# A change to a kernel

A Trainium2 kernel in Tile for eight cores. Each change is traced through the code before it is run; then its result is given, and at the end why.

## The inputs

From the reference program:

~~~python
D_MODEL = 2048
BATCH = 1
SEQ = 256
DEPTH = 1
PLE_DIM = 256
D_FF = 5632
CONV_WIDTH = D_MODEL
SC_KERNEL = 3
SSD_HEADS = 32
SSD_HEAD_DIM = 64
SSD_WIDTH = SSD_HEADS * SSD_HEAD_DIM
SSD_STATE = 128
SSD_GROUPS = 4
SSD_CONV = 4
CHUNK = 128
SSD_BC = SSD_GROUPS * SSD_STATE
SSD_XBC = SSD_WIDTH + 2 * SSD_BC
MIX_WIDTH = CONV_WIDTH + SSD_WIDTH
IN_COLS = 3 * CONV_WIDTH + SSD_WIDTH + SSD_XBC + SSD_HEADS
EPS = 1e-6
kernel_name = 'hymba_shortconv_ssd_macaron_ple'
_first_inputs = setup_float32
_narrow_inputs = setup_float32
~~~

The reference program's inputs, by name, type and shape, before any split over the cores:

~~~text
x: bfloat16 [1, 256, 2048]
p: bfloat16 [1, 1, 256, 256]
ffn1_norm: bfloat16 [1, 2048]
ffn1_w_in: bfloat16 [1, 2048, 11264]
ffn1_w_out: bfloat16 [1, 5632, 2048]
mix_norm: bfloat16 [1, 2048]
mix_w_in: bfloat16 [1, 2048, 11296]
sc_conv_w: bfloat16 [1, 3, 2048]
ssd_conv_w: bfloat16 [1, 4, 3072]
ssd_conv_b: bfloat16 [1, 3072]
ssd_dt_bias: bfloat16 [1, 32]
ssd_a_log: bfloat16 [1, 32]
ssd_d: bfloat16 [1, 32]
ssd_norm: bfloat16 [1, 2048]
mix_w_out: bfloat16 [1, 4096, 2048]
ffn2_norm: bfloat16 [1, 2048]
ffn2_w_in: bfloat16 [1, 2048, 11264]
ffn2_w_out: bfloat16 [1, 5632, 2048]
ple_norm: bfloat16 [1, 2048]
ple_w_gate: bfloat16 [1, 2048, 2048]
ple_w_proj: bfloat16 [1, 256, 2048]
final_norm: bfloat16 [2048]
~~~

## The kernel

This version passes the check below.

~~~python
import numpy as np
import ml_dtypes
from concourse import mybir, bass
BF = mybir.dt.bfloat16
F32 = mybir.dt.float32
ALU = mybir.AluOpType
ACTF = mybir.ActivationFunctionType
AX = mybir.AxisListType
ALL = ("core_a", "core_b", "hbm")
RG = [list(range(8))]
EPS = 1e-6
D = 2048
FF = 5632
FS = FF // 8
T = 128
def input_shard_spec():
    return {
        "ffn1_w_out": (None, ALL, None),
        "ffn2_w_out": (None, ALL, None),
        "ple_w_gate": (None, None, ALL),
        "ple_w_proj": (None, None, ALL),
        "mix_norm": (None, ALL),
        "ffn2_norm": (None, ALL),
        "ple_norm": (None, ALL),
        "final_norm": (ALL,),
        "sc_conv_w": (None, None, ALL),
        "ssd_dt_bias": (None, ALL),
        "ssd_a_log": (None, ALL),
        "ssd_d": (None, ALL),
        "ssd_norm": (None, ALL),
    }
def kernel(tc, ins, outs):
    nc = tc.nc
    out = outs[0]
    V, S, G, PE, SP = nc.vector, nc.scalar, nc.gpsimd, nc.tensor, nc.sync
    pid = SP.partition_id()
    pidg = G.partition_id()
    grp = pid // 2
    grpg = pidg // 2
    ident_d = nc.inline_tensor(np.eye(128, dtype=ml_dtypes.bfloat16), name="identd")
    tri_d = nc.inline_tensor(np.triu(np.ones((128, 128))).astype(ml_dtypes.bfloat16), name="trid")
    pm = np.zeros((8, 8), np.float32)
    for r in range(8):
        pm[r, r // 2 * 2] = pm[r, r // 2 * 2 + 1] = 1.0
    pm_d = nc.inline_tensor(pm, name="pairmaskd")
    from contextlib import ExitStack
    with ExitStack() as es:
        cp = es.enter_context(tc.sbuf_pool(name="const", bufs=1))
        wp = es.enter_context(tc.sbuf_pool(name="wts", bufs=1))
        ap_ = es.enter_context(tc.sbuf_pool(name="act", bufs=1))
        sp = es.enter_context(tc.sbuf_pool(name="slots", bufs=22))
        t1 = es.enter_context(tc.sbuf_pool(name="tmp1", bufs=1))
        rp = es.enter_context(tc.sbuf_pool(name="rp", bufs=8))
        rph = es.enter_context(tc.sbuf_pool(name="rph", bufs=8))
        rpf = es.enter_context(tc.sbuf_pool(name="rpf", bufs=2))
        xp = es.enter_context(tc.sbuf_pool(name="xch", bufs=3))
        hb = es.enter_context(tc.sbuf_pool(name="halves", bufs=2))
        tp = es.enter_context(tc.sbuf_pool(name="tmp", bufs=2))
        mmp = es.enter_context(tc.psum_pool(name="mm", bufs=6))
        smp = es.enter_context(tc.psum_pool(name="sm", bufs=2))
        def slot(shape):
            t = sp.tile([128, 2048], BF, name="slot")
            n = int(np.prod(shape))
            v = t[:, 0:n]
            if len(shape) == 2:
                v = v.rearrange("p (a b) -> p a b", a=shape[0])
            elif len(shape) == 3:
                v = v.rearrange("p (a b c) -> p a b c", a=shape[0], b=shape[1])
            return v
        pend = []
        credit = [22]
        def pump(n=0):
            credit[0] += n
            while pend and credit[0] > 0:
                credit[0] -= 1
                pend.pop(0)()
        def mmt():
            return mmp.tile([128, 512], F32, name="mm")
        def smt(dt=F32):
            return smp.tile([128, 512 if dt == F32 else 1024], dt, name="sm")
        xin = [slot([D]) for _ in range(2)]
        credit[0] -= 2
        xTt = [slot([8, 256]) for _ in range(2)]
        credit[0] -= 2
        ident = cp.tile([128, 128], BF, name="ident")
        S.dma_start(out=ident[:], in_=ident_d[:])
        nwr = cp.tile([16, 128], BF, name="nwr")
        S.dma_start(out=nwr[:], in_=ins["ffn1_norm"][0].rearrange("(k p) -> k p", p=128))
        man = tc.manual_schedule()
        man.__enter__()
        for q in range(4):
            SP.dma_start(out=xin[0][:, q * 512:(q + 1) * 512], in_=ins["x"][0, 0:T, q * 512:(q + 1) * 512])
            S.dma_start(out=xin[1][:, q * 512:(q + 1) * 512], in_=ins["x"][0, T:2 * T, q * 512:(q + 1) * 512])
        identf = cp.tile([128, 128], F32, name="identf")
        tri = cp.tile([128, 128], BF, name="tri")
        xown = ap_.tile([128, 2, 256], BF, name="xown")
        pin = ap_.tile([128, 2, 256], BF, name="pin")
        mw = ins["mix_w_in"]
        mwk = mw[0].rearrange("(k p) c -> p k c", p=128)
        wA = {}
        wdt = wp.tile([128, 16, 4], BF, name="wdt")
        wpp = wp.tile([128, 2, 256], BF, name="wpp")
        def small():
            credit[0] += 1
            SP.dma_start(out=xown[:], in_=ins["x"][0, :, bass.ds(pid * 256, 256)].rearrange("(h t) c -> t h c", t=T))
            SP.dma_start(out=tri[:], in_=tri_d[:])
            SP.dma_start(out=wdt[:], in_=mwk[:, :, bass.ds(pid * 4 + 11264, 4)])
            SP.dma_start(out=wpp[:], in_=ins["ple_w_proj"][0].rearrange("(k p) c -> p k c", p=128))
            SP.dma_start(out=pin[:], in_=ins["p"][0, 0].rearrange("(h t) c -> t h c", t=T))
        def load_in(f, w):
            src = w[0].rearrange("(k p) (s c) -> p k s c", p=128, s=2)
            wi = [[], []]
            wA[f] = wi
            def l1(i):
                t = slot([2, 2, 384])
                wi[0].append(t)
                kn = 2 if f == 1 else 1
                for k in range(0, 2, kn):
                    for s in range(2):
                        SP.dma_start(out=t[:, k:k + kn, s, :], in_=src[:, 2 * i + k:2 * i + k + kn, s, bass.ds(pid * FS, 384)])
            def l2(i):
                n = 3 if i < 5 else 1
                t = slot([3, 640])
                wi[1].append(t)
                kn = n if f == 1 else 1
                for k in range(0, n, kn):
                    ks = slice(3 * i + k, 3 * i + k + kn)
                    SP.dma_start(out=t[:, k:k + kn, 0:320], in_=src[:, ks, 0, bass.ds(pid * FS + 384, 320)])
                    SP.dma_start(out=t[:, k:k + kn, 384:640], in_=src[:, ks, 1, bass.ds(pid * FS + 384, 256)])
                SP.dma_start(out=t[:, 0:n, 320:384], in_=src[:, 3 * i:3 * i + n, 1, bass.ds(pid * FS + 640, 64)])
            pend.extend([lambda i=i: l1(i) for i in range(8)] + ([small] if f == 1 else []) + [lambda i=i: l2(i) for i in range(6)])
        wO = {}
        def load_out(f, w):
            wo = []
            wO[f] = wo
            def l(k):
                t = slot([D])
                wo.append(t)
                r0 = k * 128 if k < 5 else FS - 128
                cut = [0, 1024, 2048] if f == 1 else [0, 384, 768, 1152, 1536, 1792, 2048]
                for q in range(len(cut) - 1):
                    c = slice(cut[q], cut[q + 1])
                    SP.dma_start(out=t[:, c], in_=w[0, r0:r0 + 128, c])
            pend.extend([lambda k=k: l(k) for k in range(6)])
        load_in(1, ins["ffn1_w_in"])
        pump()
        load_out(1, ins["ffn1_w_out"])
        pump()
        mhalf = cp.tile([128, 1], F32, name="mhalf")
        G.memset(mhalf[:], -0.5)
        ones = cp.tile([128, 128], BF, name="ones")
        G.memset(ones[:], 1.0)
        onesf = cp.tile([128, 128], F32, name="onesf")
        G.memset(onesf[:], 1.0)
        ubuf = ap_.tile([128, 4, 3 + 256], BF, name="ubuf")
        G.memset(ubuf[:, :, 0:3], 0.0)
        vbuf = ap_.tile([128, 2, 2 + 256], BF, name="vbuf")
        G.memset(vbuf[:, :, 0:2], 0.0)
        aneg = cp.tile([128, 4], F32, name="aneg")
        hid5 = [ap_.tile([128, T], BF, name=f"hid5_{h}") for h in range(2)]
        V.tensor_copy(identf[:], ident[:])
        def rstd_col(ms, name):
            r = ap_.tile([128, 1], F32, name=name)
            G.tensor_tensor(out=r[:], in0=ms, in1=mhalf[:], op=ALU.pow)
            return r
        def bdiag(r):
            dg = tp.tile([128, 128], F32, name="dg")
            V.tensor_scalar(out=dg[:], in0=identf[:], scalar1=r[:], scalar2=None, op0=ALU.mult)
            return dg
        def bcast(r, dst, ps=None, dg=None):
            dg = dg or bdiag(r)
            first = ps is None
            if first:
                ps = smt()[:, 0:128]
            PE.matmul(ps, onesf[:], dg[:], start=first, stop=True, skip_group_check=True)
            V.tensor_copy(dst, ps)
        def mk(n, shape, dt, pool, name):
            return [pool.tile([128, 8] + shape, dt, name=name) for _ in range(n)]
        class Box:
            pass
        def bufs(pool_r, pool_h, n_extra):
            b = Box()
            b.r8 = [mk(2, [T], BF, pool_r, "r8") for _ in range(2)]
            b.hT = [mk(2, [T], BF, pool_h, "hT") for _ in range(2)]
            b.ss = [ap_.tile([128, 8], F32, name=f"ssa{n_extra}{h}") for h in range(2)]
            return b
        def allof(b):
            return [t[:] for h in range(2) for t in (b.r8[h] + b.hT[h] + [b.ss[h]])]
        def send_g(cc, sem, dst, src, pat):
            n = cc.remote_dma_broadcast_einops(dst, src, remote_sem=sem, repeat=pat)
            cc.wait_inc(sem, n, acquire=[dst])
        def send_x(cc, sem, dst, src):
            n = cc.remote_dma_broadcast_einops(dst, src, remote_sem=sem, rearrange="R p S t -> S p R t")
            cc.wait_inc(sem, n, acquire=[dst])
        def op_start():
            return [[None, None], [None, None]]
        def op_mm(st, a, w, rhs, lo, hi, nk, by_bank=False):
            if lo == 0:
                st[a] = [mmt(), mmt()]
            for k, s in ([(k, s) for k in range(lo, hi) for s in range(8)] if not by_bank else
                         [(k, s + 4 * g_) for g_ in range(2) for k in range(lo, hi) for s in range(4)]):
                if True:
                    ps = st[a][s // 4]
                    PE.matmul(ps[:, (s % 4) * T:(s % 4 + 1) * T], w[k][:, (2 * s + a) * 128:(2 * s + a + 1) * 128], rhs(k),
                              start=(k == 0 and s % 4 == 0), stop=(k == nk - 1), skip_group_check=True)
        def op_send(st, a, cc, b, h):
            part = xp.tile([128, 8, T], BF, name="part")
            V.tensor_copy(part[:, 0:4, :].rearrange("p s t -> p (s t)"), st[a][0][:])
            S.copy(part[:, 4:8, :].rearrange("p s t -> p (s t)"), st[a][1][:])
            send_x(cc, b.sx[h][a], b.r8[h][a][:], part[:])
        def rs_piece(cc, b, h, a, ph, on_pe=False):
            scale, hprev, hnew, snw, hpn, hnn, nwn = ph
            hs = slice(h * T, (h + 1) * T)
            if a == 0:
                b.sq = tp.tile([128, 2, T], BF, name="sq")
            if on_pe:
                ps = smt()
                for r in range(8):
                    PE.matmul(ps[:, 0:T], ident[:], b.r8[h][a][:, r, :], start=(r == 0), stop=(r == 7))
                sm = ps[:, 0:T]
            else:
                sm_ = tp.tile([128, T], F32, name="rsum")
                V.tensor_reduce(out=sm_[:], in_=b.r8[h][a][:].rearrange("p r t -> p t r"), op=ALU.add, axis=AX.X)
                sm = sm_[:]
            pay = hb.tile([128, T], BF, name="pay")
            V.scalar_tensor_tensor(out=pay[:], in0=sm, scalar=snw[:, a:a + 1], in1=hpn[:, a, hs], op0=ALU.mult, op1=ALU.add)
            send_g(cc, b.sh[h][a], b.hT[h][a][:], pay[:], "R p t -> S p R t")
            V.scalar_tensor_tensor(out=hnew[:, a, hs], in0=sm, scalar=scale, in1=hprev[:, a, hs], op0=ALU.mult, op1=ALU.add)
            S.activation(out=b.sq[:, a, :], in_=hnew[:, a, hs], func=ACTF.Square)
            if hnn is not None:
                S.activation(out=hnn[:, a, hs], in_=hnew[:, a, hs], func=ACTF.Copy, scale=nwn[:, a:a + 1])
        def ss_send(cc, b, h):
            ps = smt()
            for a in range(2):
                PE.matmul(ps[:, 0:1], b.sq[:, a, :], ones[:, 0:1], start=(a == 0), stop=(a == 1))
            ssl = tp.tile([128, 1], F32, name="ssl")
            V.tensor_scalar(out=ssl[:], in0=ps[:, 0:1], scalar1=1.0 / D, scalar2=EPS / 8, op0=ALU.mult, op1=ALU.add)
            send_g(cc, b.s1[h], b.ss[h][:], ssl[:], "R p f -> S p (R f)")
        def ss_get(b, h, name):
            ss = tp.tile([128, 1], F32, name="sst")
            V.tensor_reduce(out=ss[:], in_=b.ss[h][:], op=ALU.add, axis=AX.X)
            return rstd_col(ss[:], name)
        def hk(b, h):
            return [(2 * r + a, b.hT[h][a][:, r, :]) for a in range(2) for r in range(8)]
        def sems_of(cc, b, it):
            b.sx = [[next(it), next(it)] for _ in range(2)]
            b.sh = [[next(it), next(it)] for _ in range(2)]
            b.s1 = [next(it), next(it)]
        def swig(psg, psu, rs, hid, P, N):
            g1 = tp.tile([128, 256], F32, name="g1")
            u1 = tp.tile([128, 256], F32, name="u1")
            sg = tp.tile([128, 256], F32, name="sg")
            V.tensor_mul(g1[0:P, 0:N], psg, rs[0:P, :])
            S.activation(out=sg[0:P, 0:N], in_=g1[0:P, 0:N], func=ACTF.Silu)
            V.tensor_mul(u1[0:P, 0:N], psu, rs[128 - P:128, :] if P < 128 else rs)
            V.tensor_mul(hid, sg[0:P, 0:N], u1[0:P, 0:N])
        def win(f, k, j, s):
            wi = wA[f]
            if j < 3:
                return wi[0][k // 2][:, k % 2, s, j * 128:(j + 1) * 128]
            c = 256 if j == 5 else s * 384 + (j - 3) * 128
            return wi[1][k // 3][:, k % 3, c:c + 128]
        hid1 = [ap_.tile([128, 256], BF, name=f"hid1_{j}") for j in range(6)]
        def in_mm(us, k, ju):
            for i, j in enumerate(ju):
                for s in range(1 if j == 5 else 2):
                    PE.matmul(us[i][:, s * 256:(s + 1) * 256], win(1, k, j, s), xTt[k // 8][:, k % 8, :],
                              start=(k == 0 and s == 0), stop=(k == 15), skip_group_check=True)
        def in_ev(us, ju):
            for i, j in enumerate(ju):
                if j == 5:
                    swig(us[i][0:64, 0:256], us[i][64:128, 0:256], rs1[:], hid1[5][64:128, :], 64, 256)
                else:
                    swig(us[i][:, 0:256], us[i][:, 256:512], rs1[:], hid1[j][:], 128, 256)
        G.memset(hid1[5][0:64, :], 0.0)
        for h in range(2):
            G.memset(hid5[h][0:64, :], 0.0)
        junk = t1.tile([128, 512], BF, name="junk")
        ss4 = t1.tile([128, 2, 5], F32, name="ss4")
        G.memset(ss4[:, :, 4], EPS)
        rows = cp.tile([12, 512], BF, name="rows")
        cols = cp.tile([128, 4, 12], F32, name="cols")
        cwx, cbx = cols[:, :, 0:4], cols[:, :, 4]
        scw = cols[:, 0:2, 5:8]
        nwm, nw2, nwp, nws = (cols[:, 0:2, 8 + i] for i in range(4))
        G.dma_start(out=rows[5:8, 0:256], in_=ins["sc_conv_w"][0])
        for i, nm in enumerate(("mix_norm", "ffn2_norm", "ple_norm", "ssd_norm")):
            G.dma_start(out=rows[8 + i:9 + i, 0:256], in_=ins[nm][0:1, :])
        convs = []
        def rvec(name, src, n):
            b = cp.tile([128, n], BF, name=name + "b")
            f = cp.tile([128, n], F32, name=name + "f")
            G.dma_start(out=b[:], in_=src.unsqueeze(0).to_broadcast([128, n]))
            convs.append((f, b))
            return f
        dtb = rvec("dtb", ins["ssd_dt_bias"][0], 4)
        alog = rvec("alog", ins["ssd_a_log"][0], 4)
        for c, n, off in ((0, 256, pidg * 256), (256, 128, grpg * 128 + 2048), (384, 128, grpg * 128 + 2560)):
            G.dma_start(out=rows[0:4, c:c + n], in_=ins["ssd_conv_w"][0, :, bass.ds(off, n)])
            G.dma_start(out=rows[4:5, c:c + n], in_=ins["ssd_conv_b"][0:1, bass.ds(off, n)])
        dskb = cp.tile([128, 2], BF, name="dskb")
        dsk = cp.tile([128, 2], F32, name="dsk")
        dsrc = ins["ssd_d"][0].rearrange("(q j) -> j q", j=2)
        for j in range(2):
            G.dma_start(out=dskb[64 * j:64 * j + 64, :], in_=dsrc[j:j + 1, :].to_broadcast([64, 2]))
        convs.append((dsk, dskb))
        pmask = cp.tile([128, 8], F32, name="pmask")
        G.dma_start(out=pmask[:], in_=pm_d[bass.ds(pidg, 1), :].to_broadcast([128, 8]))
        nwf = rvec("nwf", ins["final_norm"][:], 256)
        nw1 = cp.tile([128, 16], F32, name="nw1")
        wps = mmt()
        for _ in range(6):
            PE.matmul(wps[:], ones[:], ones[:].unsqueeze(1).to_broadcast([128, 4, 128]), start=True, stop=True)
        ps = smt(BF)
        PE.transpose(ps[:, 0:16], nwr[:], ident[0:16, 0:16])
        V.tensor_copy(nw1[:], ps[:, 0:16])
        def xtr(k):
            ps = smt(BF) if k % 2 else mmp.tile([128, 1024], BF, name="mm")
            for h in range(2):
                PE.transpose(ps[:, h * T:(h + 1) * T], xin[h][:, k * 128:(k + 1) * 128], ident[:])
            o = xTt[k // 8][:, k % 8, :]
            if k % 2 == 0:
                V.tensor_scalar(out=o, in0=ps[:, 0:256], scalar1=nw1[:, k:k + 1], scalar2=None, op0=ALU.mult)
            else:
                S.activation(out=o, in_=ps[:, 0:256], func=ACTF.Copy, scale=nw1[:, k:k + 1])
        us = [mmt() for _ in range(3)]
        for k in range(8):
            xtr(k)
        for k in range(16):
            if k + 8 < 16:
                xtr(k + 8)
            in_mm(us, k, (0, 1, 2))
        for h in range(2):
            for q in range(4):
                S.activation(out=junk[:], in_=xin[h][:, q * 512:(q + 1) * 512], func=ACTF.Square, scale=D ** -0.5, accum_out=ss4[:, h, q:q + 1])
        pump(2)
        rs1 = ap_.tile([128, 256], F32, name="rs1")
        rr = []
        for h in range(2):
            ss = tp.tile([128, 1], F32, name="ssx")
            V.tensor_reduce(out=ss[:], in_=ss4[:, h, :], op=ALU.add, axis=AX.X)
            rr.append(rstd_col(ss[:], f"rstdx{h}"))
        U = {}
        def lu(u, offs, i):
            t = slot([8, 256])
            U.setdefault(u, []).append(t)
            n = 256 // len(offs)
            kn = {"c": 1, "x": 2, "b": 2}.get(u, 4)
            for q in range(8 // kn):
                ks = slice(i * 8 + q * kn, i * 8 + (q + 1) * kn)
                for s, off in enumerate(offs):
                    SP.dma_start(out=t[:, q * kn:(q + 1) * kn, s * n:(s + 1) * n], in_=mwk[:, ks, bass.ds(off, n)])
        for u, offs in (("bc", (grp * 128 + 10240, grp * 128 + 10752)), ("xs", (pid * 256 + 8192,)), ("z", (pid * 256 + 6144,)),
                        ("c", (pid * 256 + 2048,)), ("x", (pid * 256 + 4096,)), ("b", (pid * 256,))):
            pend.extend([lambda u=u, offs=offs, i=i: lu(u, offs, i) for i in range(2)])
        wmo = []
        def lmo(k):
            t = slot([D])
            wmo.append(t)
            off = (k // 2) * 2048 + (k % 2) * 128
            for q in range(4):
                SP.dma_start(out=t[:, q * 512:(q + 1) * 512], in_=ins["mix_w_out"][0, bass.ds(pid * 256 + off, 128), q * 512:(q + 1) * 512])
        pend.extend([lambda k=k: lmo(k) for k in range(4)])
        load_in(2, ins["ffn2_w_in"])
        load_out(2, ins["ffn2_w_out"])
        wg = []
        def lg(i):
            t = slot([8, 256])
            wg.append(t)
            for q in range(4):
                ks = slice(i * 8 + q * 2, i * 8 + q * 2 + 2)
                SP.dma_start(out=t[:, q * 2:q * 2 + 2, :], in_=ins["ple_w_gate"][0].rearrange("(k p) c -> p k c", p=128)[:, ks, :])
        pend.extend([lambda i=i: lg(i) for i in range(2)])
        pump()
        for f, b in convs:
            G.tensor_copy(f[:], b[:])
        ps = smt(BF)
        for i in range(4):
            n = 12 if i < 2 else 5
            PE.transpose(ps[:, i * 12:i * 12 + n], rows[0:n, i * 128:(i + 1) * 128], ident[0:n, 0:n])
        for i in range(2):
            n = 5 if i else 12
            V.tensor_copy(cols[:, 2 * i:2 * i + 2, 0:n], ps[:, 24 * i:24 * i + 24].rearrange("p (i n) -> p i n", i=2)[:, :, 0:n])
        nwh = cp.tile([128, 2, 3], F32, name="nwh")
        V.tensor_scalar(out=nwh[:], in0=cols[:, 0:2, 8:11], scalar1=0.5, scalar2=None, op0=ALU.mult)
        dgx = cp.tile([128, 4, 4, 128], BF, name="dgx")
        dgs = cp.tile([128, 2, 3, 128], BF, name="dgs")
        ju = (3, 4, 5)
        us2 = [mmt() for _ in range(3)]
        for k in range(16):
            in_mm(us2, k, ju)
            if k == 7:
                for h in range(2):
                    bcast(rr[h], rs1[:, h * T:(h + 1) * T])
                in_ev(us, (0, 1, 2))
                pump(8)
                for i in range(4):
                    for j in range(4):
                        G.tensor_scalar(out=dgx[:, i, j, :], in0=ident[:], scalar1=cwx[:, i, j:j + 1], scalar2=None, op0=ALU.mult)
                for i in range(2):
                    for j in range(3):
                        G.tensor_scalar(out=dgs[:, i, j, :], in0=ident[:], scalar1=scw[:, i, j:j + 1], scalar2=None, op0=ALU.mult)
        in_ev(us2[:1], ju[:1])
        for h in range(2):
            for i, j in list(enumerate(ju))[1:]:
                hs = slice(h * T, (h + 1) * T)
                us_ = slice(256 + h * T, 256 + (h + 1) * T)
                if j == 5:
                    swig(us2[i][0:64, hs], us2[i][64:128, hs], rs1[:, hs], hid1[5][64:128, hs], 64, T)
                else:
                    swig(us2[i][:, hs], us2[i][:, us_], rs1[:, hs], hid1[j][:, hs], 128, T)
        S.preload_act_table_set("natural_log_exp_and_others")
        S.activation(out=aneg[:], in_=alog[:], func=ACTF.Exp)
        V.tensor_scalar(out=aneg[:], in0=aneg[:], scalar1=-1.0, scalar2=None, op0=ALU.mult)
        pump(8)
        NSEM = 22
        bm, bf = bufs(rp, rph, "m"), bufs(rp, rph, "f")
        sg2 = [ap_.tile([128, 8], F32, name=f"sga{h}") for h in range(2)]
        cm = tc.collective(replica_groups=RG, shared_outs=allof(bm) + allof(bf) + [t[:] for t in sg2], sems=NSEM)
        cc = cm.__enter__()
        it = iter(cc.sems)
        sems_of(cc, bm, it)
        sems_of(cc, bf, it)
        sgs = [next(it), next(it)]
        hh = [hb.tile([128, 2, 256], F32, name="hres") for _ in range(2)]
        hn = [hb.tile([128, 2, 256], F32, name="hnrm") for _ in range(2)]
        h0, h1 = hh
        h2, h3 = h0, h1
        wo = wO[1]
        r1 = lambda h: (lambda k: hid1[k][:, h * T:(h + 1) * T])
        A, B = op_start(), op_start()
        op_mm(A, 0, wo, r1(0), 0, 3, 6)
        op_mm(A, 1, wo, r1(0), 0, 3, 6, True)
        ps = smt(BF)
        for a in range(2):
            for h in range(2):
                PE.transpose(ps[:, (a * 2 + h) * T:(a * 2 + h + 1) * T], xown[:, h, a * 128:(a + 1) * 128], ident[:])
        S.copy(h0[:].rearrange("p a t -> p (a t)"), ps[:, 0:512])
        for a in range(2):
            V.tensor_scalar(out=hn[0][:, a, :], in0=ps[:, a * 256:(a + 1) * 256], scalar1=nwm[:, a:a + 1], scalar2=None, op0=ALU.mult)
        phm = (0.5, h0, h1, nwh[:, :, 0], hn[0], hn[1], nw2)
        phf = (1.0, h1, h2, nw2, hn[1], hn[0], nwp)
        php = (0.5, h2, h3, nwh[:, :, 2], hn[0], None, None)
        pT = ap_.tile([128, 2, 256], BF, name="pT")
        ps = smt(BF)
        for a in range(2):
            for h in range(2):
                PE.transpose(ps[:, (a * 2 + h) * T:(a * 2 + h + 1) * T], pin[:, h, a * 128:(a + 1) * 128], ident[:])
        S.copy(pT[:].rearrange("p a t -> p (a t)"), ps[:, 0:512])
        op_mm(A, 0, wo, r1(0), 3, 6, 6)
        op_send(A, 0, cc, bm, 0)
        op_mm(A, 1, wo, r1(0), 3, 6, 6)
        op_send(A, 1, cc, bm, 0)
        rs_piece(cc, bm, 0, 0, phm)
        op_mm(B, 0, wo, r1(1), 0, 6, 6)
        op_send(B, 0, cc, bm, 1)
        rs_piece(cc, bm, 0, 1, phm)
        op_mm(B, 1, wo, r1(1), 0, 6, 6)
        op_send(B, 1, cc, bm, 1)
        between = [lambda: (ss_send(cc, bm, 0), rs_piece(cc, bm, 1, 0, phm))]
        later = [lambda: rs_piece(cc, bm, 1, 1, phm), lambda: None, lambda: ss_send(cc, bm, 1)]
        def run_later():
            if later:
                later.pop(0)()
        pump(6)
        st_sb = ap_.tile([128, 256], BF, name="st_sb")
        def mixer(h):
            t0 = h * T
            kt = hk(bm, h)
            def unit(u, mid=None):
                ps = mmt()
                for s in range(2):
                    if s == 1 and mid:
                        mid()
                    for i, (k, act) in enumerate(kt):
                        PE.matmul(ps[:, s * T:(s + 1) * T], U[u][k // 8][:, k % 8, s * 128:(s + 1) * 128], act,
                                  start=(i == 0), stop=(i == 15))
                if h == 1:
                    pump(2)
                return ps[:, 0:2 * T].rearrange("p (s t) -> p s t", s=2)
            pss = [mmt(), mmt()]
            for a in range(2):
                for u, ps in zip(("bc", "xs"), pss):
                    for s in range(2):
                        for i, (k, act) in enumerate(kt[8 * a:8 * a + 8]):
                            PE.matmul(ps[:, s * T:(s + 1) * T], U[u][k // 8][:, k % 8, s * 128:(s + 1) * 128], act,
                                      start=(a == 0 and s == 0 and i == 0), stop=(a == 1 and i == 7), skip_group_check=True)
                if a == 0 and between:
                    between.pop(0)()
            if h == 1:
                pump(4)
            pbc, pxs = (ps[:, 0:2 * T].rearrange("p (s t) -> p s t", s=2) for ps in pss)
            psd = pss[0][:, 2 * T:2 * T + 4]
            for i, (k, act) in enumerate(kt):
                PE.matmul(psd, act, wdt[:, k, :], start=False, stop=(i == 15), skip_group_check=True)
            S.preload_act_table_set("natural_log_exp_and_others")
            rs = hb.tile([128, T], F32, name="rsm")
            r = ss_get(bm, h, f"rstd_m{h}")
            bcast(r, rs[:], pss[1][:, 2 * T:3 * T])
            rsb = rs[:].unsqueeze(1).to_broadcast([128, 2, T])
            xc = hb.tile([128, 4, T], BF, name="xc")
            def conv_in(ps, i0):
                V.tensor_mul(ubuf[:, i0:i0 + 2, 3 + t0:3 + t0 + T], ps, rsb)
            def conv_mm(i0):
                pcv = smt()
                for s in range(2):
                    for j in range(4):
                        PE.matmul(pcv[:, s * T:(s + 1) * T], dgx[:, i0 + s, j, :], ubuf[:, i0 + s, t0 + j:t0 + j + T], start=(j == 0), stop=(j == 3))
                return pcv
            def conv_act(pcv, i0):
                for s in range(2):
                    S.activation(out=xc[:, i0 + s, :], in_=pcv[:, s * T:(s + 1) * T], func=ACTF.Silu, bias=cbx[:, i0 + s:i0 + s + 1])
            draw = tp.tile([128, 4], F32, name="draw")
            V.scalar_tensor_tensor(out=draw[:], in0=psd, scalar=r[:], in1=dtb[:], op0=ALU.mult, op1=ALU.add)
            dab = tp.tile([128, 4], F32, name="dab")
            S.activation(out=dab[:], in_=draw[:], func=ACTF.Abs)
            S.activation(out=dab[:], in_=dab[:], func=ACTF.Exp, scale=-1.0)
            S.activation(out=dab[:], in_=dab[:], func=ACTF.Ln, bias=1.0)
            conv_in(pbc, 2)
            conv_in(pxs, 0)
            yield
            dt = hb.tile([128, 4], F32, name="dt")
            V.scalar_tensor_tensor(out=dt[:], in0=draw[:], scalar=0.0, in1=dab[:], op0=ALU.max, op1=ALU.add)
            Af = tp.tile([128, 4], F32, name="Af")
            V.tensor_mul(Af[:], dt[:], aneg[:])
            Ah = tp.tile([128, 2, 4], BF, name="Ah")
            V.tensor_copy(Ah[:, 0, :], Af[:])
            V.tensor_sub(Ah[:, 1, :], Af[:], Ah[:, 0, :])
            run_later()
            rs2 = tp.tile([128, T], F32, name="rs2")
            G.tensor_tensor(out=rs2[:], in0=rs[:], in1=rs[:], op=ALU.mult)
            cs = hb.tile([128, 4], F32, name="cs")
            pcb = mmt()
            if h == 0:
                dec = ap_.tile([128, 4], F32, name="dec")
            psz = mmt()
            pc = psz[:, 2 * T:2 * T + 8]
            def cums():
                for i in range(2):
                    PE.matmul(pc[:, 0:4], tri[:], Ah[:, i, :], start=False, stop=(i == 1), skip_group_check=True)
                if h == 0:
                    for i in range(2):
                        PE.matmul(pc[:, 4:8], ones[:], Ah[:, i, :], start=False, stop=(i == 1), skip_group_check=True)
                for hd in range(4):
                    for i in range(2):
                        PE.matmul(pcb[:, hd * T:(hd + 1) * T], Ah[:, i, hd:hd + 1].to_broadcast([128, 128]), tri[:], start=(i == 0), stop=(i == 1))
            for s in range(2):
                for i, (k, act) in enumerate(kt):
                    PE.matmul(psz[:, s * T:(s + 1) * T], U["z"][k // 8][:, k % 8, s * 128:(s + 1) * 128], act,
                              start=(s == 0 and i == 0), stop=(i == 15), skip_group_check=True)
                if s == 0:
                    pcv2, pcv0 = conv_mm(2), conv_mm(0)
                    conv_act(pcv2, 2)
                    conv_act(pcv0, 0)
            cums()
            if h == 1:
                pump(2)
            z1 = t1.tile([128, 2, T], F32, name="z1")
            V.tensor_mul(z1[:], psz[:, 0:2 * T].rearrange("p (s t) -> p s t", s=2), rsb)
            sz = hb.tile([128, 2, T], F32, name="sz")
            S.activation(out=sz[:], in_=z1[:], func=ACTF.Silu)
            run_later()
            V.tensor_copy(cs[:], pc[:, 0:4])
            if h == 0:
                V.tensor_sub(dec[:], pc[:, 4:8], cs[:])
                S.activation(out=dec[:], in_=dec[:], func=ACTF.Exp)
            Dm = t1.tile([128, 4, T], F32, name="Dm")
            for hd in range(4):
                V.tensor_scalar(out=Dm[:, hd, :], in0=pcb[:, hd * T:(hd + 1) * T], scalar1=cs[:, hd:hd + 1], scalar2=0.0, op0=ALU.subtract, op1=ALU.min)
            Em = t1.tile([128, 4, T], BF, name="Em")
            S.activation(out=Em[:].rearrange("p h t -> p (h t)"), in_=Dm[:].rearrange("p h t -> p (h t)"), func=ACTF.Exp)
            if h == 1:
                Ec = t1.tile([128, 4, T], BF, name="Ec")
                S.activation(out=Ec[:].rearrange("p h t -> p (h t)"), in_=pcb[:], func=ACTF.Exp)
            Mm = t1.tile([128, 4, T], BF, name="Mm")
            Xd = t1.tile([128, 4, 64], BF, name="Xd")
            g = hb.tile([128, 2, T], F32, name="g")
            gq = tp.tile([128, 2, T], BF, name="gq")
            if h == 0:
                Xe = t1.tile([128, 4, 64], BF, name="Xe")
                Bt = t1.tile([128, 128], BF, name="Bt")
            else:
                EC = t1.tile([128, 4, T], BF, name="EC")
            def ssd1():
                pX = smt()
                PE.matmul(pX[:, 0:T], xc[:, 2, :], xc[:, 3, :], start=True, stop=True)
                CBm = tp.tile([128, T], BF, name="CBm")
                for q in range(3 if h == 0 else 2):
                    PE.matmul(pX[:, (1 + q) * T:(2 + q) * T], xc[:, q, :], ident[:], start=True, stop=True)
                V.tensor_mul(CBm[:], pX[:, 0:T], tri[:])
                V.tensor_mul(Xd[:], pX[:, T:3 * T].rearrange("p (h c) -> p h c", h=4), dt[:].unsqueeze(2).to_broadcast([128, 4, 64]))
                V.tensor_mul(Mm[:], Em[:], CBm[:].unsqueeze(1).to_broadcast([128, 4, T]))
                if h == 0:
                    S.copy(Bt[:], pX[:, 3 * T:4 * T])
                else:
                    V.tensor_mul(EC[:], Ec[:], xc[:, 3, :].unsqueeze(1).to_broadcast([128, 4, T]))
            def ssd2():
                py = mmt()
                for hd in range(4):
                    q, j = hd // 2, hd % 2
                    o = py[64 * j:64 * j + 64, q * T:(q + 1) * T]
                    PE.matmul(o, Xd[:, hd, :], Mm[:, hd, :], start=True, stop=(h == 0))
                    if h == 1:
                        PE.matmul(o, st_sb[:, hd * 64:(hd + 1) * 64], EC[:, hd, :], start=False, stop=True)
                for q in range(2):
                    V.scalar_tensor_tensor(out=g[:, q, :], in0=xc[:, q, :], scalar=dsk[:, q:q + 1], in1=py[:, q * T:(q + 1) * T], op0=ALU.mult, op1=ALU.add)
                V.tensor_mul(g[:], g[:], sz[:])
                S.activation(out=gq[:], in_=g[:], func=ACTF.Square)
                if h == 0:
                    V.tensor_mul(Xe[:], Xd[:], dec[:].unsqueeze(2).to_broadcast([128, 4, 64]))
            def ssd3():
                pg = smt()
                for q in range(2):
                    PE.matmul(pg[:, 0:1], gq[:, q, :], ones[:, 0:1], start=(q == 0), stop=(q == 1))
                sgl = hb.tile([128, 1], F32, name="sgl")
                V.tensor_scalar(out=sgl[:], in0=pg[:, 0:1], scalar1=1.0 / 512, scalar2=EPS / 2, op0=ALU.mult, op1=ALU.add)
                send_g(cc, sgs[h], sg2[h][:], sgl[:], "R p f -> S p (R f)")
                if h == 0:
                    pst = smt()
                    PE.matmul(pst[:, 0:256], Bt[:], Xe[:].rearrange("p h c -> p (h c)"), start=True, stop=True)
                    S.copy(st_sb[:], pst[:, 0:256])
            psc = unit("c", ssd1)
            c1 = t1.tile([128, 2, T], F32, name="c1")
            V.tensor_mul(c1[:], psc, rs2[:].unsqueeze(1).to_broadcast([128, 2, T]))
            run_later()
            psx = unit("x")
            V.tensor_mul(vbuf[:, :, 2 + t0:2 + t0 + T], psx, c1[:])
            ssd2()
            pbs = []
            for s in range(2):
                ps = mmt()
                for i, (k, act) in enumerate(kt):
                    PE.matmul(ps[:, 0:T], U["b"][k // 8][:, k % 8, s * 128:(s + 1) * 128], act, start=(i == 0), stop=(i == 15))
                pbs.append(ps)
                if s == 0:
                    pcv = smt()
                    for c in range(2):
                        for j in range(3):
                            PE.matmul(pcv[:, c * T:(c + 1) * T], dgs[:, c, j, :], vbuf[:, c, t0 + j:t0 + j + T], start=(j == 0), stop=(j == 2))
            if h == 1:
                pump(2)
            cv = t1.tile([128, 2, T], F32, name="cv")
            V.tensor_mul(cv[:], pcv[:, 0:2 * T].rearrange("p (s t) -> p s t", s=2), rsb)
            ssd3()
            ya = hb.tile([128, 2, T], BF, name="ya")
            for s in range(2):
                V.tensor_mul(ya[:, s, :], pbs[s][:, 0:T], cv[:, s, :])
            run_later()
            st = op_start()
            rh = lambda k: (ya if k < 2 else yb)[:, k % 2, :]
            for k in range(2):
                for a in range(2):
                    op_mm(st, a, wmo, rh, k, k + 1, 4)
            sgm = tp.tile([128, 8], F32, name="sgm")
            V.tensor_mul(sgm[:], sg2[h][:], pmask[:])
            ssg = tp.tile([128, 1], F32, name="ssg")
            V.tensor_reduce(out=ssg[:], in_=sgm[:], op=ALU.add, axis=AX.X)
            rg = rstd_col(ssg[:], f"rg{h}")
            dgg = bdiag(rg)
            yb = hb.tile([128, 2, T], BF, name="yb")
            def gnorm():
                rsg = tp.tile([128, T], F32, name="rsg")
                bcast(rg, rsg[:], dg=dgg)
                for q in range(2):
                    V.scalar_tensor_tensor(out=yb[:, q, :], in0=g[:, q, :], scalar=nws[:, q:q + 1], in1=rsg[:], op0=ALU.mult, op1=ALU.mult)
            between.append(gnorm)
            yield
            op_mm(st, 0, wmo, rh, 2, 4, 4)
            op_send(st, 0, cc, bf, h)
            op_mm(st, 1, wmo, rh, 2, 4, 4)
            op_send(st, 1, cc, bf, h)
            if h == 1:
                pump(4)
            later.extend([lambda: None] * (h == 0) + [lambda: rs_piece(ccm, bf, h, 0, phf), lambda: rs_piece(ccm, bf, h, 1, phf)] +
                         [lambda: None] * (h == 1) + [lambda: ss_send(ccm, bf, h)])
        ccm = cc
        cur = []
        ccp = lambda: cur[0]
        wo = wO[2]
        def ffn2(h):
            kt = hk(bf, h)
            rs = hb.tile([128, T], F32, name="rsf")
            hid = [hb.tile([128, T], BF, name=f"hid2_{j}") for j in range(5)] + [hid5[h]]
            pss = [mmt(), mmt()]
            for a in range(2):
                for j, ps in enumerate(pss):
                    for s in range(2):
                        for i, (k, act) in enumerate(kt[8 * a:8 * a + 8]):
                            PE.matmul(ps[:, s * T:(s + 1) * T], win(2, k, j, s), act,
                                      start=(a == 0 and s == 0 and i == 0), stop=(a == 1 and i == 7), skip_group_check=True)
                if a == 0 and between:
                    between.pop(0)()
            bcast(ss_get(bf, h, f"rstd_f{h}"), rs[:])
            yield
            for j in range(6):
                if j >= 2:
                    ps = mmt()
                    for s in range(1 if j == 5 else 2):
                        for i, (k, act) in enumerate(kt):
                            PE.matmul(ps[:, s * T:(s + 1) * T], win(2, k, j, s), act, start=(i == 0), stop=(i == 15))
                    pss.append(ps)
                if j == 1:
                    continue
                for jj in ((0, 1) if j == 0 else (j,)):
                    ps = pss[jj]
                    if jj == 5:
                        swig(ps[0:64, 0:T], ps[64:128, 0:T], rs[:], hid[5][64:128, :], 64, T)
                    else:
                        swig(ps[:, 0:T], ps[:, T:2 * T], rs[:], hid[jj][:], 128, T)
                if 2 <= j <= 4:
                    run_later()
            yield
            rh = lambda k: hid[k][:]
            st = op_start()
            op_mm(st, 0, wo, rh, 0, 6, 6)
            op_send(st, 0, ccp(), bp, h)
            run_later()
            op_mm(st, 1, wo, rh, 0, 6, 6)
            op_send(st, 1, ccp(), bp, h)
            later.extend([lambda: rs_piece(ccp(), bp, h, 0, php, h == 1), lambda: rs_piece(ccp(), bp, h, 1, php, h == 1)])
            if h == 0:
                later.append(lambda: None)
            later.append(lambda: ss_send(ccp(), bp, h))
        def ple(h):
            kt = hk(bp, h)
            hs = slice(h * T, (h + 1) * T)
            pp = smt()
            for k in range(2):
                PE.matmul(pp[:, 0:256], pT[:, k, hs], wpp[:, k, :], start=(k == 0), stop=(k == 1))
            pps = hb.tile([128, 2, T], F32, name="sz")[:].rearrange("p a t -> p (a t)")
            S.copy(pps, pp[:, 0:256])
            yield
            pg = mmt()
            h3T = hb.tile([128, 2, T], F32, name="g")[:].rearrange("p a t -> p (a t)")
            gt = t1.tile([128, 2, T], F32, name="z1")[:].rearrange("p a t -> p (a t)")
            h4 = t1.tile([128, 2, T], F32, name="c1")[:].rearrange("p a t -> p (a t)")
            junk = t1.tile([128, 2, T], F32, name="cv")[:].rearrange("p a t -> p (a t)")
            s4 = hb.tile([128, 2], F32, name="s4")
            pay = hb.tile([128, 256], BF, name="pay4")
            cc_ = [slice(c * 128, (c + 1) * 128) for c in range(2)]
            r = []
            def resid():
                pt = smt()
                for q in range(2):
                    PE.transpose(pt[:, q * 128:(q + 1) * 128], h3[:, q, hs], identf[:])
                S.copy(h3T, pt[:, 0:256])
                r.append(ss_get(bp, h, f"rstd_p{h}"))
            yield resid
            for a in range(2):
                for c in range(2):
                    for i, (k, act) in enumerate(kt[8 * a:8 * a + 8]):
                        PE.matmul(pg[:, c * 128:(c + 1) * 128], act, wg[k // 8][:, k % 8, c * 128:(c + 1) * 128],
                                  start=(a == 0 and c == 0 and i == 0), stop=(a == 1 and i == 7), skip_group_check=True)
                yield
            for cs in cc_:
                S.activation(out=gt[:, cs], in_=pg[:, cs], func=ACTF.Sigmoid, scale=r[0][:])
            for cs in cc_:
                V.tensor_mul(gt[:, cs], gt[:, cs], pps[:, cs])
            for cs in cc_:
                V.tensor_add(h4[:, cs], gt[:, cs], h3T[:, cs])
            for c, cs in enumerate(cc_):
                S.activation(out=junk[:, cs], in_=h4[:, cs], func=ACTF.Square, scale=D ** -0.5, accum_out=s4[:, c:c + 1])
                V.tensor_mul(pay[:, cs], h4[:, cs], nwf[:, cs])
            send_g(ccp(), fins[h][0], fin[h][0][:], pay[:, 0:128], "R p f -> S p R f")
            send_g(ccp(), s4s[h], s4a[h][:, 0:16], s4[:], "R p f -> S p (R f)")
            send_g(ccp(), fins[h][1], fin[h][1][:], pay[:, 128:256], "R p f -> S p R f")
            yield
            ss = tp.tile([128, 1], F32, name="ss4")
            V.tensor_reduce(out=ss[:], in_=s4a[h][:], op=ALU.add, axis=AX.X)
            rf = rstd_col(ss[:], f"rf{h}")
            ot = slot([D])
            o3 = ot.rearrange("p (r c f) -> p r c f", r=8, c=2)
            V.tensor_scalar(out=o3[:, :, 0, :], in0=fin[h][0][:], scalar1=rf[:], scalar2=None, op0=ALU.mult)
            for q in range(2):
                V.tensor_scalar(out=o3[:, 4 * q:4 * q + 4, 1, :], in0=fin[h][1][:, 4 * q:4 * q + 4, :], scalar1=rf[:], scalar2=None, op0=ALU.mult)
                (S if q and h else SP).dma_start(out=out[0, h * T:(h + 1) * T, q * 1024:(q + 1) * 1024], in_=ot[:, q * 1024:(q + 1) * 1024])
        mA, mB = mixer(0), mixer(1)
        next(mA)
        next(mA)
        next(mB)
        for _ in mA:
            pass
        next(mB)
        fA, fB = ffn2(0), ffn2(1)
        next(fA)
        for _ in mB:
            pass
        next(fA)
        cm.__exit__(None, None, None)
        bp = bufs(rp, rph, "p")
        fin = [mk(2, [128], BF, rpf, f"fin{h}") for h in range(2)]
        s4a = [ap_.tile([128, 17], F32, name=f"s4a{h}") for h in range(2)]
        for t in s4a:
            G.memset(t[:, 16:17], EPS)
        cm = tc.collective(replica_groups=RG, shared_outs=allof(bp) + [t[:] for t in fin[0] + fin[1]] + [t[:, 0:16] for t in s4a], sems=16)
        ccb = cm.__enter__()
        it = iter(ccb.sems)
        sems_of(ccb, bp, it)
        s4s, fins = [next(it), next(it)], [[next(it), next(it)], [next(it), next(it)]]
        cur.append(ccb)
        for _ in fA:
            pass
        next(fB)
        next(fB)
        pA, pB = ple(0), ple(1)
        for _ in fB:
            pass
        next(pA)
        next(pB)
        S.preload_act_table_set("sigmoid_and_others")
        rA, rB = next(pA), next(pB)
        next(pA)
        run_later()
        rA()
        next(pA)
        run_later()
        run_later()
        next(pA)
        rB()
        next(pB)
        next(pB)
        next(pB)
        for _ in pA:
            pass
        for _ in pB:
            pass
        cm.__exit__(None, None, None)
        man.__exit__(None, None, None)
~~~

## The check

Each version is built for the chip and then run in the instruction-level simulator with its race detector on. The run must end, and the outputs must be finite and agree with the reference within bounds. A version can fail by a data race, a semaphore race, a deadlock, NaN or inf, wrong values, a read of memory that it has not written, or a refusal by the build. The simulator fills memory that was never written with NaN and refuses most reads of bytes that still belong to an earlier tile. Tile gives a tile its slot at its first write; tiles of one tag take their slots in the order in which the code first writes them, while other ready work may be reordered; a deadlock over slots is found when the kernel is built.

## Change 1, to the kernel above

~~~diff
--- before.py
+++ after.py
@@ -105,6 +105,8 @@
             SP.dma_start(out=xown[:], in_=ins["x"][0, :, bass.ds(pid * 256, 256)].rearrange("(h t) c -> t h c", t=T))
             SP.dma_start(out=tri[:], in_=tri_d[:])
             SP.dma_start(out=wdt[:], in_=mwk[:, :, bass.ds(pid * 4 + 11264, 4)])
+        def small2():
+            credit[0] += 1
             SP.dma_start(out=wpp[:], in_=ins["ple_w_proj"][0].rearrange("(k p) c -> p k c", p=128))
             SP.dma_start(out=pin[:], in_=ins["p"][0, 0].rearrange("(h t) c -> t h c", t=T))
         def load_in(f, w):
@@ -126,8 +128,7 @@
                 for k in range(0, n, kn):
                     ks = slice(3 * i + k, 3 * i + k + kn)
                     SP.dma_start(out=t[:, k:k + kn, 0:320], in_=src[:, ks, 0, bass.ds(pid * FS + 384, 320)])
-                    SP.dma_start(out=t[:, k:k + kn, 384:640], in_=src[:, ks, 1, bass.ds(pid * FS + 384, 256)])
-                SP.dma_start(out=t[:, 0:n, 320:384], in_=src[:, 3 * i:3 * i + n, 1, bass.ds(pid * FS + 640, 64)])
+                    SP.dma_start(out=t[:, k:k + kn, 320:640], in_=src[:, ks, 1, bass.ds(pid * FS + 384, 320)])
             pend.extend([lambda i=i: l1(i) for i in range(8)] + ([small] if f == 1 else []) + [lambda i=i: l2(i) for i in range(6)])
         wO = {}
         def load_out(f, w):
@@ -137,7 +138,7 @@
                 t = slot([D])
                 wo.append(t)
                 r0 = k * 128 if k < 5 else FS - 128
-                cut = [0, 1024, 2048] if f == 1 else [0, 384, 768, 1152, 1536, 1792, 2048]
+                cut = [0, 512, 1024, 1536, 2048] if f == 1 else [0, 384, 768, 1152, 1536, 1792, 2048]
                 for q in range(len(cut) - 1):
                     c = slice(cut[q], cut[q + 1])
                     SP.dma_start(out=t[:, c], in_=w[0, r0:r0 + 128, c])
@@ -258,8 +259,11 @@
             wi = wA[f]
             if j < 3:
                 return wi[0][k // 2][:, k % 2, s, j * 128:(j + 1) * 128]
-            c = 256 if j == 5 else s * 384 + (j - 3) * 128
-            return wi[1][k // 3][:, k % 3, c:c + 128]
+            t = wi[1][k // 3][:, k % 3, :]
+            if j == 5:
+                return t.rearrange("p (s c) -> p s c", s=2)[:, :, 256:320]
+            c = s * 320 + (j - 3) * 128
+            return t[:, c:c + 128]
         hid1 = [ap_.tile([128, 256], BF, name=f"hid1_{j}") for j in range(6)]
         def in_mm(us, k, ju):
             for i, j in enumerate(ju):
@@ -345,7 +349,7 @@
             t = slot([8, 256])
             U.setdefault(u, []).append(t)
             n = 256 // len(offs)
-            kn = {"c": 1, "x": 2, "b": 2}.get(u, 4)
+            kn = 2
             for q in range(8 // kn):
                 ks = slice(i * 8 + q * kn, i * 8 + (q + 1) * kn)
                 for s, off in enumerate(offs):
@@ -370,7 +374,7 @@
             for q in range(4):
                 ks = slice(i * 8 + q * 2, i * 8 + q * 2 + 2)
                 SP.dma_start(out=t[:, q * 2:q * 2 + 2, :], in_=ins["ple_w_gate"][0].rearrange("(k p) c -> p k c", p=128)[:, ks, :])
-        pend.extend([lambda i=i: lg(i) for i in range(2)])
+        pend.extend([lambda i=i: lg(i) for i in range(2)] + [small2])
         pump()
         for f, b in convs:
             G.tensor_copy(f[:], b[:])
@@ -441,12 +445,6 @@
         phm = (0.5, h0, h1, nwh[:, :, 0], hn[0], hn[1], nw2)
         phf = (1.0, h1, h2, nw2, hn[1], hn[0], nwp)
         php = (0.5, h2, h3, nwh[:, :, 2], hn[0], None, None)
-        pT = ap_.tile([128, 2, 256], BF, name="pT")
-        ps = smt(BF)
-        for a in range(2):
-            for h in range(2):
-                PE.transpose(ps[:, (a * 2 + h) * T:(a * 2 + h + 1) * T], pin[:, h, a * 128:(a + 1) * 128], ident[:])
-        S.copy(pT[:].rearrange("p a t -> p (a t)"), ps[:, 0:512])
         op_mm(A, 0, wo, r1(0), 3, 6, 6)
         op_send(A, 0, cc, bm, 0)
         op_mm(A, 1, wo, r1(0), 3, 6, 6)
@@ -458,7 +456,7 @@
         op_mm(B, 1, wo, r1(1), 0, 6, 6)
         op_send(B, 1, cc, bm, 1)
         between = [lambda: (ss_send(cc, bm, 0), rs_piece(cc, bm, 1, 0, phm))]
-        later = [lambda: rs_piece(cc, bm, 1, 1, phm), lambda: None, lambda: ss_send(cc, bm, 1)]
+        later = [lambda: rs_piece(cc, bm, 1, 1, phm), lambda: ss_send(cc, bm, 1)]
         def run_later():
             if later:
                 later.pop(0)()
@@ -526,7 +524,6 @@
             Ah = tp.tile([128, 2, 4], BF, name="Ah")
             V.tensor_copy(Ah[:, 0, :], Af[:])
             V.tensor_sub(Ah[:, 1, :], Af[:], Ah[:, 0, :])
-            run_later()
             rs2 = tp.tile([128, T], F32, name="rs2")
             G.tensor_tensor(out=rs2[:], in0=rs[:], in1=rs[:], op=ALU.mult)
             cs = hb.tile([128, 4], F32, name="cs")
@@ -559,7 +556,6 @@
             V.tensor_mul(z1[:], psz[:, 0:2 * T].rearrange("p (s t) -> p s t", s=2), rsb)
             sz = hb.tile([128, 2, T], F32, name="sz")
             S.activation(out=sz[:], in_=z1[:], func=ACTF.Silu)
-            run_later()
             V.tensor_copy(cs[:], pc[:, 0:4])
             if h == 0:
                 V.tensor_sub(dec[:], pc[:, 4:8], cs[:])
@@ -572,6 +568,7 @@
             if h == 1:
                 Ec = t1.tile([128, 4, T], BF, name="Ec")
                 S.activation(out=Ec[:].rearrange("p h t -> p (h t)"), in_=pcb[:], func=ACTF.Exp)
+            run_later()
             Mm = t1.tile([128, 4, T], BF, name="Mm")
             Xd = t1.tile([128, 4, 64], BF, name="Xd")
             g = hb.tile([128, 2, T], F32, name="g")
@@ -671,7 +668,7 @@
             op_send(st, 1, cc, bf, h)
             if h == 1:
                 pump(4)
-            later.extend([lambda: None] * (h == 0) + [lambda: rs_piece(ccm, bf, h, 0, phf), lambda: rs_piece(ccm, bf, h, 1, phf)] +
+            later.extend([lambda: rs_piece(ccm, bf, h, 0, phf), lambda: rs_piece(ccm, bf, h, 1, phf)] +
                          [lambda: None] * (h == 1) + [lambda: ss_send(ccm, bf, h)])
         ccm = cc
         cur = []
@@ -805,6 +802,12 @@
         pA, pB = ple(0), ple(1)
         for _ in fB:
             pass
+        pT = ap_.tile([128, 2, 256], BF, name="pT")
+        ps = smt(BF)
+        for a in range(2):
+            for h in range(2):
+                PE.transpose(ps[:, (a * 2 + h) * T:(a * 2 + h + 1) * T], pin[:, h, a * 128:(a + 1) * 128], ident[:])
+        S.copy(pT[:].rearrange("p a t -> p (a t)"), ps[:, 0:512])
         next(pA)
         next(pB)
         S.preload_act_table_set("sigmoid_and_others")
~~~

### Trace

1. Hunks in order.
 - `small` is split. `wpp` and `pin` loads move into `small2`, which also does `credit[0] += 1`.
 - `l2` loads 320 up columns in one DMA at 320:640, so the separate 64-column DMA goes.
 - `load_out(1)` cuts rows into four pieces.
 - `win` takes j=5 as two 64-column runs and changes the up offset to `s * 320`.
 - `lu` uses `kn = 2` for every unit.
 - `small2` joins `pend` last, after the two `lg` entries.
 - The `pT` transposes (one `smt` bank, tile `pT`) move from before the first sends to after `fB`.
 - `later` loses one `None` at the start and one for h=0. The mixer loses two `run_later()` calls and gains one after `Ec`.

2. `l2` and `win`: do they address the same columns? FS is 704, and 384 + 320 = 704, so `bass.ds(pid * FS + 384, 320)` ends at this core's block end. The gate lies at 0:320 and the up part at 320:640. For j=3, s=1 reads 320:448; for j=4, s=1 reads 448:576. For j=5 the rearrange gives 640 = 2 x 320, and `[:, :, 256:320]` picks 256:320 and 576:640. The first 64 output partitions are gate and the last 64 are up, as `in_ev` expects with `us[i][0:64]` and `us[i][64:128]`. The last load, i=5, has n=1 and k=15, read as `wi[1][5][:, 0, :]`. Every column read has been loaded.

3. Is the j=5 stationary operand legal? It is [128, 2, 64] with partitions from dim 0 and later dims stepping 320 and 1 inside the row (640 elements), 128 columns in all. The SBUF page of the Trainium skill makes every later dim an element step along the partition, and this pattern stays inside the slot. The Trainium skill does not say that a two-run stationary operand is refused, and the printed lines do not show the builder's shape test. This leaves a small uncertainty.

4. `load_out(1)` and `lu`: the cuts 0, 512, 1024, 1536, 2048 cover the row. With `kn = 2`, q runs 0..3 and ks covers i*8 to i*8+8; for "bc", n=128 and two offsets fill 256. Coverage is complete.

5. Is `later` still in step? The start list is [rs(1,1), ss(1)]. The second part of `mA` now calls `run_later` after `Ec`, after `c1` and after `ya`: rs, then ss, then nothing. `mB` starts after that, so `bm.hT[1][1]` and `bm.ss[1]` have their sends written before they are read. The rest of `mA` appends [rs0, rs1, ss]. The second part of `mB` pops all three, and `fA` starts only then with `hk(bf, 0)` and `ss_get(bf, 0)`. The rest of `mB` appends [rs0, rs1, None, ss], with the same consumer calls in `ffn2` as before. The order holds.

6. `small2`: does it run at all? Entries run only in `while pend and credit[0] > 0`, so the credits must be counted.
 - Start 22, minus 2 for `xin` and 2 for `xTt`: 18.
 - `load_in(1)` queues 8 + `small` + 6 = 15. The first `pump()` pops all 15; `small` returns one. 18 - 15 + 1 = 4.
 - `load_out(1)` queues 6; `pump()` pops 4, leaving credit 0 and 2 entries.
 - `pump(2)` after the squares pops those 2. Credit 0, `pend` empty.

7. The second queue: units 6 x 2 = 12, `lmo` 4, `load_in(2)` 8 + 6 = 14 (no `small` for f=2), `load_out(2)` 6, `lg` 2. That is 38 entries, then `small2` as the 39th. The bare `pump()` after it has credit 0 and pops nothing.

8. Credits given afterwards:
 - `pump(8)` at k == 7: 8.
 - `pump(8)` after `aneg`: 16.
 - `pump(6)` before `st_sb`: 22.
 - In `mixer(1)`: `pump(4)` gives 26, `pump(2)` after `cums` 28, `unit("c")` 30, `unit("x")` 32, `pump(2)` after "b" 34, `pump(4)` after the sends 38.
 - `mixer(0)` gives none, being guarded by `h == 1`. `ffn2`, `ple` and the tail call no `pump`.

9. The final `pump(4)` pops entries 35 to 38, the last being the second `lg`. Credit is then 0 and `credit[0] > 0` is false, so the loop stops with `small2` still in `pend`. Its own `credit[0] += 1` sits inside the function and cannot help it start. In the earlier layout `small` sat in mid-queue with credit 9 left before it, so its refund arrived. Here nothing calls `small2` later.

10. What follows? `pin` and `wpp` are tiles made by `ap_.tile` and `wp.tile`; their only writers are the two DMAs in `small2`. The moved block reads `pin[:, h, a * 128:(a + 1) * 128]` in `PE.transpose`, and `ple` reads `wpp[:, k, :]` as the moving operand. Neither tile ever has a first write, so neither has valid bytes on any schedule. The read of `pin` comes first in program order.

11. The moved `pT` block otherwise: one `smt(BF)` tile, four 128-column transposes into 0:512, copied before `next(pA)` reads `pT`. It is sound apart from its source.

12. Weighing: the never-run `small2` is certain and independent of timing, since it is decided by Python counting while the kernel is traced. The two-run stationary operand in `win` is only an open point. Were the unwritten read let through, NaN would follow, but the read of unwritten memory is met before that. The forecast is a read of `pin` that nothing has written.

Verdict before the run: it reads memory that it has not written, or goes out of bounds (chance of passing: 3 in 100).

### Result

The version was refused by the build.

~~~text
AssertionError: matmul: the stationary operand (lhsT) lowers to [[2048, 128], [320, 2], [1, 64]], which must be a [K, M] pattern with exactly one free dimension (got 3 dims including the partition dim); slice or rearrange lhsT so its free dims merge (the compiler back end: "RHS AP can only have one free dimension")
~~~

## Trying a fix

The message rejects the stationary operand [[2048, 128], [320, 2], [1, 64]]: 2048 is the slot's row, and the two later dims are the change's `rearrange("p (s c) -> p s c", s=2)[:, :, 256:320]` in `win`. Gate and up tails start 320 apart with 64 columns each, so they cannot merge into one free dimension. A repair must put the tails side by side. One 320-column up load cannot do that, since its tail comes last, so the 256 + 64 split and the matching offsets return. A second fault stands behind it: `small2` is entry 39 and the later pumps give 38 credits, so `pin` and `wpp` are never loaded. Queued before the two `lg` entries, it starts with 2 credits left and refunds its own; an extra credit would also do, but would overstate the slots.

~~~diff
--- before.py
+++ after.py
@@ -129,5 +129,6 @@
                     ks = slice(3 * i + k, 3 * i + k + kn)
                     SP.dma_start(out=t[:, k:k + kn, 0:320], in_=src[:, ks, 0, bass.ds(pid * FS + 384, 320)])
-                    SP.dma_start(out=t[:, k:k + kn, 320:640], in_=src[:, ks, 1, bass.ds(pid * FS + 384, 320)])
+                    SP.dma_start(out=t[:, k:k + kn, 384:640], in_=src[:, ks, 1, bass.ds(pid * FS + 384, 256)])
+                SP.dma_start(out=t[:, 0:n, 320:384], in_=src[:, 3 * i:3 * i + n, 1, bass.ds(pid * FS + 640, 64)])
             pend.extend([lambda i=i: l1(i) for i in range(8)] + ([small] if f == 1 else []) + [lambda i=i: l2(i) for i in range(6)])
         wO = {}
@@ -260,9 +261,6 @@
             if j < 3:
                 return wi[0][k // 2][:, k % 2, s, j * 128:(j + 1) * 128]
-            t = wi[1][k // 3][:, k % 3, :]
-            if j == 5:
-                return t.rearrange("p (s c) -> p s c", s=2)[:, :, 256:320]
-            c = s * 320 + (j - 3) * 128
-            return t[:, c:c + 128]
+            c = 256 if j == 5 else s * 384 + (j - 3) * 128
+            return wi[1][k // 3][:, k % 3, c:c + 128]
         hid1 = [ap_.tile([128, 256], BF, name=f"hid1_{j}") for j in range(6)]
         def in_mm(us, k, ju):
@@ -375,5 +373,5 @@
                 ks = slice(i * 8 + q * 2, i * 8 + q * 2 + 2)
                 SP.dma_start(out=t[:, q * 2:q * 2 + 2, :], in_=ins["ple_w_gate"][0].rearrange("(k p) c -> p k c", p=128)[:, ks, :])
-        pend.extend([lambda i=i: lg(i) for i in range(2)] + [small2])
+        pend.extend([small2] + [lambda i=i: lg(i) for i in range(2)])
         pump()
         for f, b in convs:
~~~

With the tails at 256:384, j=5 reads 128 adjacent columns and the operand has one free dimension. The last `pump(4)` runs entries 35 and 36, then `small2` at no net cost, then both `lg` loads, which ends at credit 0 with `pend` empty. `pin` and `wpp` are then written before the moved transposes and `ple` read them. The shortened `later` list keeps its order of sends and readers. The remaining risk is a fault in the moved block or in the regrouped loads. Chance of passing: 90 in 100.

The patched version passed the check.

The run confirms that the two mends together pass. The patch cures the refusal, but gives up the change's single up load for the 256 + 64 split. The `small2` move was not tested alone, and the patched version was not run on a chip. "A repair must put the tails side by side" is too strong: two 64-column matmuls per k, into output partitions 0:64 and 64:128 as `ssd2` does, are another place to mend, untried. "One 320-column up load cannot do that" is too strong as well: with the up block at 0:320 and the gate load split instead, its tail at 320:384, the tails would meet, though the two halves of the j=5 output would then be swapped for `swig`; this is untried too.

## Why change 1 failed

The builder's message gives the deciding rule: a stationary operand is a [K, M] pattern with exactly one free dimension. Before the change, the separate 64-column load into 320:384 protected `win`: it set the last up columns directly after gate columns 256:320, so j=5 was one run with step 1. Moving `small2` has no part in this refusal.

On a chip. The build refuses this version, so no program exists and nothing reaches a chip.

The trace in hindsight. Step 3 reached the deciding operand and wrote its steps correctly, then left it as "a small uncertainty". It rested on the partition rule of the SBUF page, which bears on a different question, and left the builder's shape test open instead of taking it as the likely fault. The printed code hinted otherwise: the earlier `l2` spent an extra DMA to bring the two tails together, and every other stationary operand in the kernel has one free dim. Step 12 then ranked this point below the `small2` fault.

The count of steps 6 to 8 behind that second fault holds, but the build stopped before any read of `pin` or `wpp`, and no run tested the fault alone. In the patched version `small2` is entry 37, ahead of the two `lg` entries, so its refund lets all 39 run.

Step 9 has a slip: 18 − 8 leaves credit 10 before `small`, and 9 only after its own decrement.

To carry over. When a change alters the layout of a tile used as lhsT, or the slice taken from it, write the [step, count] list of each matmul's lhsT slice and check that its free dims merge into one, as the builder's message requires, before tracing later faults.
